# A change to a kernel

A Trainium2 kernel in Tile. Each change is traced through the code before it is run; then its result is given, and at the end why.

## The inputs

From the reference program:

~~~python
D_MODEL = 1024
BATCH = 1
SEQ = 512
DEPTH = 1
GLA_HEADS = 4
GLA_DK = 64
GLA_DV = 128
GLA_LOWRANK = 16
GLA_TAU = 16.0
GLA_CHUNK = 64
MOBA_HEADS = 8
MOBA_DH = 64
MOBA_BLOCK = 256
MOBA_TOPK = 3
MOBA_QCHUNK = 128
REL_BUCKETS = 32
REL_MAX_DIST = 128
MEM_LEN = 256
MEM_HEADS = 4
MEM_DH = 128
N_GROUPS = 4
EXPERTS_PER_GROUP = 8
N_EXPERTS = N_GROUPS * EXPERTS_PER_GROUP
TOPK_IN_GROUP = 2
D_EXPERT = 512
MOE_BLOCK = 128
EPS = 1e-6
GLA_QK = GLA_HEADS * GLA_DK
GLA_V = GLA_HEADS * GLA_DV
MOBA_W = MOBA_HEADS * MOBA_DH
MEM_W = MEM_HEADS * MEM_DH
IN_SPLITS = (GLA_QK, GLA_QK, GLA_V, GLA_V, GLA_LOWRANK, MOBA_W, MOBA_W, MOBA_W, D_MODEL, D_MODEL)
D_IN = sum(IN_SPLITS)
SPLIT_POINTS = tuple(sum(IN_SPLITS[:i + 1]) for i in range(len(IN_SPLITS) - 1))
kernel_name = 'hybrid_gla_moba_hmoe_block'
_drawn_inputs = setup_inputs
def setup_inputs(seed: int = 0) -> dict:
    key = jax.random.key(seed)
    ks = jax.random.split(key, 26)
    f32 = jnp.float32
    L = DEPTH
    def nrm(k, shape, scale):
        return jax.random.normal(k, shape, f32) * scale
    def gain(k, shape):
        return 1.0 + 0.02 * jax.random.normal(k, shape, f32)
    return {
        'x': nrm(ks[0], (BATCH, SEQ, D_MODEL), 1.0),
        'mem': nrm(ks[1], (BATCH, MEM_LEN, D_MODEL), 1.0),
        'g_mem': gain(ks[2], (D_MODEL,)),
        'rel_bias': nrm(ks[3], (REL_BUCKETS, MOBA_HEADS), 0.5),
        'g_mix': gain(ks[4], (L, D_MODEL)),
        'w_in': nrm(ks[5], (L, D_MODEL, D_IN), D_MODEL ** -0.5),
        'w_alpha_up': nrm(ks[6], (L, GLA_LOWRANK, GLA_QK), GLA_LOWRANK ** -0.5),
        'b_alpha': nrm(ks[7], (L, GLA_QK), 0.1),
        'g_gla_head': gain(ks[8], (L, GLA_HEADS, GLA_DV)),
        'w_proj_gla': nrm(ks[9], (L, GLA_V, D_MODEL), GLA_V ** -0.5),
        'w_proj_moba': nrm(ks[10], (L, MOBA_W, D_MODEL), MOBA_W ** -0.5),
        'w_out': nrm(ks[11], (L, D_MODEL, D_MODEL), D_MODEL ** -0.5),
        'g_cross': gain(ks[12], (L, D_MODEL)),
        'w_cq': nrm(ks[13], (L, D_MODEL, MEM_W), D_MODEL ** -0.5),
        'w_ckv': nrm(ks[14], (L, D_MODEL, 2 * MEM_W), D_MODEL ** -0.5),
        'w_co': nrm(ks[15], (L, MEM_W, D_MODEL), MEM_W ** -0.5),
        'g_moe': gain(ks[16], (L, D_MODEL)),
        'w_router_group': nrm(ks[17], (L, D_MODEL, N_GROUPS), D_MODEL ** -0.5),
        'b_router_group': nrm(ks[18], (L, N_GROUPS), 0.01),
        'w_router_expert': nrm(ks[19], (L, D_MODEL, N_EXPERTS), D_MODEL ** -0.5),
        'b_router_expert': nrm(ks[20], (L, N_EXPERTS), 0.01),
        'w_exp_gate': nrm(ks[21], (L, N_EXPERTS, D_MODEL, D_EXPERT), D_MODEL ** -0.5),
        'w_exp_up': nrm(ks[22], (L, N_EXPERTS, D_MODEL, D_EXPERT), D_MODEL ** -0.5),
        'w_exp_down': nrm(ks[23], (L, N_EXPERTS, D_EXPERT, D_MODEL), D_EXPERT ** -0.5),
        'g_final': gain(ks[24], (D_MODEL,)),
    }
def setup_inputs(seed=0):
    import zlib
    import numpy as np
    out = dict(_drawn_inputs(seed))
    spreads = {}
    factors = {'g_mem': 6.391,
     'g_gla_head': 3.826,
     'g_cross': 8.0,
     'b_router_group': 22.688,
     'b_router_expert': 26.8,
     'g_final': 8.145,
     'g_moe': 8.0}
    for name, (base, spread) in spreads.items():
        noise = np.random.default_rng([zlib.crc32(name.encode()), seed]).standard_normal(out[name].shape)
        drawn = base * np.exp(spread * noise) if base else spread * noise
        out[name] = __import__('jax').numpy.asarray(drawn.astype(out[name].dtype))
    for name, factor in factors.items():
        out[name] = (out[name] * factor).astype(out[name].dtype)
    return out
~~~

## The kernel

This version passes the check below. Parts that the changes do not touch are left out, as marked.

~~~python
import math
from contextlib import ExitStack
from itertools import islice
import numpy as np
import concourse.bass as bass
import concourse.tile as tile
from concourse import mybir
from concourse._compat import with_exitstack
F32 = mybir.dt.float32
F32R = mybir.dt.float32r
BF16 = mybir.dt.bfloat16
I16 = mybir.dt.int16
I32 = mybir.dt.int32
U8 = mybir.dt.uint8
U32 = mybir.dt.uint32
AF = mybir.ActivationFunctionType
ALU = mybir.AluOpType
AX = mybir.AxisListType
P = 128
T = 512
NT = T // P
D = 1024
KD = D // P
NE = 32
CAP = 64
ESTR = 512
NX = (2 * T) // CAP
MASKED = -1.0e30
LOWEST = -3.0e38
EPS = 1e-6
def _t5_buckets():
    n = np.arange(256)
    nf = np.maximum(n, 1).astype(np.float32)
    large = 16 + (np.log(nf / np.float32(16)) / np.float32(math.log(8.0)) * np.float32(16)).astype(np.int32)
    large = np.minimum(large, 31)
    return np.where(n < 16, n, large)
def _shape_constants():
    p = np.arange(P)
    tri = ((p[:, None] <= p[None, :]) & (p[:, None] // 64 == p[None, :] // 64)).astype(np.float32)
    upper = (p[:, None] < p[None, :]).astype(np.float32)
    jcode = np.array([ESTR * e + s for e in range(4) for s in range(CAP)], np.int16).view(np.float32)
    e512 = np.arange(NE, dtype=np.float32) * ESTR
    row = np.concatenate([jcode, e512, np.arange(NE, dtype=np.float32), np.arange(NX, dtype=np.float32)])
    keep = np.concatenate(
        [np.eye(P, dtype=np.float32), np.tile(row, (P, 1)), (p % CAP).astype(np.float32)[:, None]], axis=1
    )
    onehot = np.zeros((P, 256), np.float32)
    bucket = _t5_buckets()
    for u in range(256):
        onehot[bucket[255 - u], u] += 1.0
        onehot[31, u] -= 1.0
    early = np.concatenate([tri, upper, onehot], axis=1)
    return np.ascontiguousarray(keep), np.ascontiguousarray(early)
C_KEEP, C_EARLY = _shape_constants()
def bcast_rows(ap, n):
    return bass.AP(tensor=ap.tensor, offset=ap.offset, ap=[[0, P], [1, n]])
@with_exitstack
def block_kernel(ctx, tc, x, mem, g_mem, rel_bias, g_mix, w_in, w_alpha_up, b_alpha, g_gla_head, w_proj_gla,
                 w_proj_moba, w_out, g_cross, w_cq, w_ckv, w_co, g_moe, w_router_group, b_router_group,
                 w_router_expert, b_router_expert, w_exp_gate, w_exp_up, w_exp_down, g_final, c_keep, c_early,
                 out):
    nc = tc.nc
    V, S, G, PE, SY = nc.vector, nc.scalar, nc.gpsimd, nc.tensor, nc.sync
# ... lines 64 to 67 left out
    cp = ctx.enter_context(tc.tile_pool(name="cp", bufs=1))
    bp = ctx.enter_context(tc.tile_pool(name="bp", bufs=NB))
    mp = ctx.enter_context(tc.tile_pool(name="mp", bufs=MB))
    sp = ctx.enter_context(tc.tile_pool(name="sp", bufs=4))
    pp = ctx.enter_context(tc.tile_pool(name="pp", bufs=8, space=bass.MemoryType.PSUM))
    dp = ctx.enter_context(tc.tile_pool(name="dp", bufs=1, space=bass.MemoryType.DRAM))
    ctx.enter_context(tc.manual_schedule(engines=MANUAL))
    def blk(name, shape, dt=F32):
        return bp.tile([P] + list(shape), dt, tag="b", name=name)
    packed = []
    def med(name, shape, dt=F32, parts=P):
        if packed and name in ("oha", "hid"):
            return packed[0](shape)
        return mp.tile([parts] + list(shape), dt, tag="m", name=name)
    def small(name, shape, dt=F32):
        few = math.prod(shape) <= 8
        return sp.tile([P] + list(shape), dt, tag="few" if few else f"s_{name}", name=name, bufs=NS if few else 1)
    def ps(name, shape, parts=P):
        return pp.tile([parts] + list(shape), F32, tag="p", name=name)
    def cut(b):
        at = [0]
        def take(shape, dt=F32):
            size = math.prod(shape) * mybir.dt.size(dt) // 4
            o, at[0] = at[0], at[0] + size
            ap = b[:, o:at[0]]
            if dt != F32:
                ap = ap.bitcast(dt)
            return ap.rearrange("p (a b) -> p a b", b=shape[-1]) if len(shape) > 1 else ap
        return take
    def rows2(name, n, w=T, dt=F32):
        per = 1024 // w
        b = [blk(f"{name}{i}", [per, w], dt) for i in range(-(-n // per))]
        return [b[k // per][:, k % per, :] for k in range(n)]
    def hilo(name, n=KD, w=T):
        return rows2(name + "h", n, w, F32R), rows2(name + "l", n, w, F32R)
    def f(ap):
        return ap.bitcast(F32)
    def mm3(o, lh, ll, rh, rl, first, last):
        PE.matmul(o, lh, rh, start=first, stop=False)
        PE.matmul(o, lh, rl, start=False, stop=False)
        PE.matmul(o, ll, rh, start=False, stop=last)
    def mm(o, l, r, first=True, last=True, **kw):
        PE.matmul(o, l, r, start=first, stop=last, **kw)
    def tcol(t):
        return slice(t * P, (t + 1) * P)
    marks = set()
    def weave(main, fill):
        for req in main:
            if isinstance(req, str):
                while req not in marks:
                    next(fill)
            else:
                while req > 0:
                    step = next(fill, None)
                    if step is None:
                        break
                    req -= step
    def drain(*gens):
        for g in gens:
            for _ in g:
                pass
    def steps(g, n):
        for _ in range(n):
            next(g, None)
    def chain(*gens):
        for g in gens:
            yield from g
    plan, loaded, ready, used = [], [], [], [0]
    def wview(w):
        return w.rearrange("(k p) n -> p k n", p=P)
    def add_feat(w, c0, nt):
        for i in range(nt):
            plan.append((wview(w)[:, :, c0 + i * P:c0 + (i + 1) * P], KD, P))
    def add_rows(w, c0, n, kparts=(4, 4)):
        kk = 0
        for kn in kparts:
            plan.append((wview(w)[:, kk:kk + kn, c0:c0 + n], kn, n))
            kk += kn
# ... lines 146 to 166 left out
    for c in range(2):
        for q in range(2):
            plan.append((wview(w_co)[:, 2 * q:2 * q + 2, 512 * c:512 * c + 512], 2, 512))
    def split(hi, lo, src, eng=V):
        S.activation(hi, src, AF.Copy)
        eng.tensor_tensor(lo, src, f(hi), op=ALU.subtract)
    def wload(n):
        while len(loaded) < min(n, len(plan)):
            src, k, w = plan[len(loaded)]
            raw = blk("wraw", [k, w])
            SY.dma_start(raw, src)
            loaded.append(raw)
    def wsplit(n, eng=V):
        wload(n)
        while len(ready) < min(n, len(plan)):
            _, k, w = plan[len(ready)]
            hi, lo = blk("whi", [k, w], F32R), blk("wlo", [k, w], F32R)
            split(hi, lo, loaded[len(ready)], eng)
            ready.append((hi, lo))
    def wnext(k, n):
        i = used[0]
        assert plan[i][1:] == (k, n), (i, plan[i][1:], k, n)
        used[0] += 1
        wload(i + 1 + AHEAD)
        wsplit(i + 1 + SAHEAD)
        return ready[i]
    keep = cp.tile([P, C_KEEP.shape[1]], F32, name="keep")
    x_in = [blk(f"xi{t}", [D]) for t in range(NT)]
    g_row = bp.tile([1, D], F32, tag="b", name="g_row")
# ... lines 196 to 205 left out
    ident = keep[:, 0:128]
# ... lines 207 to 211 left out
    first, route = cut(blk("first", [D])), cut(blk("route", [D]))
# ... lines 213 to 220 left out
    neghalf = cp.tile([P, 4], F32, name="neghalf")
    ones_c = cp.tile([P, 1], BF16, name="ones_c")
# ... lines 223 to 230 left out
    def keep_warm(n):
        o = ps("warm", [P])
        for _ in range(n):
            mm(o, ones_b, ones_b)
# ... lines 235 to 238 left out
        g_ps = ps("gb_ps", [512])
# ... lines 240 to 255 left out
    def norm_rows(rows, gain):
        return scaled_rows(rows, rms_scale(rows), gain)
    def scaled_rows(rows, r, gain):
        xr = blk("xr", [D])
        V.scalar_tensor_tensor(xr, rows, r, gain, op0=ALU.mult, op1=ALU.mult)
        return xr
    class Feat:
        def __init__(self, name, n=KD, w=T):
            self.per = 1024 // w
            self.hb = [blk(f"{name}h{i}", [self.per, w], F32R) for i in range(n // self.per)]
            self.lb = [blk(f"{name}l{i}", [self.per, w], F32R) for i in range(n // self.per)]
            self.hi = [self.hb[k // self.per][:, k % self.per, :] for k in range(n)]
            self.lo = [self.lb[k // self.per][:, k % self.per, :] for k in range(n)]
        def put(self, k0, cols, src):
            parts = [((k0 + j) // self.per, src[:, j:j + self.per, :]) for j in range(0, src.shape[1], self.per)]
            for b, part in parts:
                S.activation(self.hb[b][:, :, cols], part, AF.Copy)
            for b, part in parts:
                V.tensor_tensor(self.lb[b][:, :, cols], part, f(self.hb[b][:, :, cols]), op=ALU.subtract)
    def to_feat(xr, dst, t, between=lambda: None):
        for h in range(2):
            if h:
                between()
            t_ps = ps("tps", [4, P])
            for j in range(4):
                PE.transpose(t_ps[:, j, :], xr[:, (4 * h + j) * P:(4 * h + j + 1) * P], ident)
            dst.put(4 * h, tcol(t), t_ps)
    def feat(o, wh, wl, xh, xl, us=0.65):
        nk = len(xh)
        for k in range(nk):
            mm3(o, wh[:, k, :], wl[:, k, :], xh[k], xl[k], k == 0, k == nk - 1)
            yield us
    def in_feat(n, evac, src, mark=None, w=T):
        for i in range(n):
            wh, wl = wnext(KD, P)
            o = ps("fo", [w])
            yield from feat(o, wh, wl, src.hi, src.lo, 0.65 * w / T)
            evac(i, o)
        marks.add(mark)
    def in_rows(n, evac, src, nt=NT, mark=None):
        acc = [ps(f"ro{t}", [n]) for t in range(nt)]
# ... lines 297 to 313 left out
    V.tensor_tensor_reduce(out=junk[:, 1], in0=x_in[0][:, 512:], in1=x_in[0][:, 512:], scale=1.0 / D, scalar=EPS,
                           op0=ALU.mult, op1=ALU.add, accum_out=ssq[:, 1:2])
# ... lines 316 to 332 left out
    used[0] = 5
# ... lines 334 to 365 left out
    tbd = dp.tile([8, P, 384], F32, name="tbd")
    tbias = []
    def load_bias():
        SY.dma_start(tbd, tb.rearrange("h (a u) -> h a u", a=1).to_broadcast([8, P, 384]))
        tbias.extend(rows2("tbias", 8, 256))
        tap = tbd[:, :, :]
        for h in range(8):
            SY.dma_start(tbias[h], bass.AP(tensor=tap.tensor, offset=tap.offset + 127 + P * 384 * h,
                                           ap=[[383, P], [1, 256]]))
    kmT, qmT, vm = [], [], []
    halves = slice(0, 64), slice(64, 128)
    def keys(i, o):
        hl = rows2(f"km{i}", 4, dt=F32R)
        for a, own in enumerate(halves):
# ... lines 380 to 383 left out
        for a, own in enumerate(halves):
# ... lines 385 to 388 left out
        for a, own in enumerate(halves):
# ... lines 390 to 393 left out
    def queries(i, o):
        rows = rows2(f"qm{i}", 2, dt=F32R)
        for a, own in enumerate(halves):
            S.activation(rows[a][own], o[own], AF.Copy, scale=0.125)
        for a, own in enumerate(halves):
            V.scalar_tensor_tensor(rows[a][halves[1 - a]], o[own], 0.125, f(rows[a][own]), op0=ALU.mult,
                                   op1=ALU.subtract)
            qmT.append(rows[a])
    def project():
        yield from in_feat(2, lambda i, o: S.activation(qk[2 + i], o, AF.Copy), hT)
        yield from in_feat(2, lambda i, o: S.activation(qk[i], o, AF.Copy, scale=0.125), hT, mark="qk")
        for j in range(2):
            yield from in_rows(256, lambda t, o: S.activation(vg[t][:, 256 * j:256 * j + 256], o, AF.Copy), hT)
        marks.add("v")
        yield from in_feat(4, keys, hT)
        yield from in_feat(4, queries, hT)
        vm.extend(rows2("vm", NT))
        for j in range(2):
            yield from in_rows(256, lambda t, o: S.activation(vm[t][:, 256 * j:256 * j + 256], o, AF.Copy), hT)
    gla_out = []
    def gla():
# ... lines 415 to 443 left out
        def c3(ap):
            return ap.rearrange("p (c t) -> p c t", t=64)
# ... lines 446 to 497 left out
        for t in range(NT):
            G.tensor_tensor(rg[t], rg[t], ghb, op=ALU.mult)
        def finish(t, ot):
            t_ps = ps("ogt", [4, P])
            for h in range(4):
                PE.transpose(t_ps[:, h, :], ot[:, h, :], ident)
            og.put(0, tcol(t), t_ps)
# ... lines 505 to 544 left out
    def gates():
        for z in (zg, zm):
            z.extend(rows2("z", 8))
            yield from in_feat(8, lambda i, o: S.activation(z[i], o, AF.Copy), hT)
    def moba():
        def scores(hp, i):
            L = (i + 1) * P
# ... lines 552 to 575 left out
        def normalise(i, res):
            for pr, sm in res:
                if i > 1:
                    V.tensor_tensor(sm[:, 0:1], sm[:, 0:1], sm[:, 1:2], op=ALU.add)
                ri = small("ri", [1])
                V.reciprocal(ri, sm[:, 0:1])
                V.tensor_scalar(pr[:, 0:(i + 1) * P], pr[:, 0:(i + 1) * P], ri, None, op0=ALU.mult)
        def transposed(i, res):
            pts = []
            for pr, _ in res:
                t_ps = ps("ptp", [i + 1, P])
                for j in range(i + 1):
                    PE.transpose(t_ps[:, j, :], pr[:, tcol(j)], ident)
                pt = med("pt", [i + 1, P])
                S.activation(pt, t_ps, AF.Copy)
                pts.append(pt)
            return pts
        def values(hp, i, pts, o_ps):
            for j in range(i + 1):
                for half in range(2):
                    h = 2 * hp + half
                    sl = slice(64 * half, 64 * half + 64)
                    mm(o_ps[sl, tcol(i)], vm[j][:, h * 64:(h + 1) * 64], pts[half][:, j, :], j == 0, j == i,
                       skip_group_check=True)
        items = [(hp, i) for hp in range(4) for i in range(NT)]
        prev, o_ps = None, {}
        def finish(hp, i, pts):
            if i == 0:
                o_ps[hp] = ps("mo_ps", [T])
            values(hp, i, pts, o_ps[hp])
            if i == NT - 1:
                split(om.hi[hp], om.lo[hp], o_ps[hp])
# ... lines 608 to 654 left out
    def out_half(c):
        wos = [wnext(2, 512) for q in range(4)]
        def part(o, t, ks):
            for k in ks:
                mm3(o, mT.hi[k][:, tcol(t)], mT.lo[k][:, tcol(t)], wos[k // 2][0][:, k % 2, :],
                    wos[k // 2][1][:, k % 2, :], k == 0, k == KD - 1)
# ... lines 661 to 689 left out
    def queries(h, o):
        split(qc[0][h], qc[1][h], o)
        if h == 1:
            S.activation(small("warm", [1]), neghalf[:, 0:1], AF.Exp)
        wsplit(used[0] + QW[h])
# ... lines 695 to 707 left out
    gcol = cp.tile([P, KD], F32, name="gcol")
# ... lines 709 to 714 left out
    gfeat = cp.tile([P, KD], F32, name="gfeat")
    V.tensor_copy(gfeat.rearrange("p (q j) -> p j q", j=2), gps2)
    V.tensor_tensor(wr, wr, gcol.rearrange("p (k a) -> p k a", a=1).to_broadcast([P, KD, 40]), op=ALU.mult)
    SC = 1.0 / math.sqrt(128.0)
# ... lines 719 to 723 left out
    def c_scores(t):
        sc_c[t] = [ps("cs_ps", [2, 256]) for hh in range(2)]
        for h in range(4):
            mm3(sc_c[t][h // 2][:, h % 2, :], qc[0][h][:, tcol(t)], qc[1][h][:, tcol(t)], kc[0][:, h, :], kc[1][:, h, :],
                True, True)
# ... lines 729 to 740 left out
    def c_normalise(t):
        for pr, sm in pr_c[t]:
            ri = small("ri2", [2])
            V.reciprocal(ri, sm)
            for a in range(2):
                V.tensor_scalar(pr[:, a, :], pr[:, a, :], ri[:, a:a + 1], None, op0=ALU.mult)
    def c_transpose(t):
        pt_c[t] = ptc = blk("ptc", [4, 2, P])
        for hh, (pr, _) in enumerate(pr_c.pop(t)):
            t_ps = ps("ptc_ps", [4, P])
            for a in range(2):
                for j in range(2):
                    PE.transpose(t_ps[:, 2 * a + j, :], pr[:, a, tcol(j)], ident)
            S.activation(ptc[:, 2 * hh:2 * hh + 2].rearrange("p a j q -> p (a j) q"), t_ps, AF.Copy)
    def c_values(t):
        ptc = pt_c.pop(t)
        o_ps = ps("co_ps", [4, P])
        for h in range(4):
            for j in range(2):
                mm(o_ps[:, h, :], vc[:, j, tcol(h)], ptc[:, h, j, :], j == 0, j == 1)
        oc[t] = med("och", [4, P], F32R), med("ocl", [4, P], F32R)
        split(*oc[t], o_ps)
# ... lines 763 to 775 left out
    def c_residual(t, c):
        xs = x_sb[t][:, 512 * c:512 * c + 512]
        V.tensor_tensor(xs, x2o.pop((t, c)), xs, op=ALU.add)
        junk = med("sqj", [512])
        S.activation(junk, xs, AF.Square, scale=1.0 / math.sqrt(D), accum_out=ssq[t][:, c:c + 1])
    def c_feat(t, h):
        t_ps = ps("hx_ps", [4, P])
        for j in range(4):
            PE.transpose(t_ps[:, j, :], x_sb[t][:, (4 * h + j) * P:(4 * h + j + 1) * P], ident)
        S.activation(hx[t][:, 4 * h:4 * h + 4, :], t_ps, AF.Copy)
    def c_logits(t):
        l_ps = ps("l_ps", [40])
        for k in range(KD):
            mm(l_ps, hx[t][:, k, :], wr[:, k, :], k == 0, k == KD - 1)
        V.scalar_tensor_tensor(lg[:, t, :], l_ps, r2[t], rbias, op0=ALU.mult, op1=ALU.add)
    def c_scale(t):
        ms = small("ms", [1])
        V.scalar_tensor_tensor(ms, ssq[t][:, 0:1], EPS, ssq[t][:, 1:2], op0=ALU.add, op1=ALU.add)
        r2[t] = small("rr", [1])
        G.tensor_tensor(r2[t], ms, neghalf[:, 0:1], op=ALU.pow)
    def paired(x):
        return x.rearrange("a (q p j) -> a q j p", p=P, j=2)
    def c_high(t):
        S.activation(xrh[t].rearrange("a (q j p) -> a q j p", p=P, j=2), paired(x_sb[t]), AF.Copy, scale=r2[t])
    def c_low(t):
        for q in range(KD // 2):
            h = slice(2 * q * P, 2 * (q + 1) * P)
            lo, hi = (x[t][:, h].rearrange("a (j p) -> a j p", j=2) for x in (xrl, xrh))
            V.scalar_tensor_tensor(lo, x_sb[t][:, h].rearrange("a (p j) -> a j p", j=2), r2[t], f(hi), op0=ALU.mult,
                                   op1=ALU.subtract)
    def load_gate_up(e):
        for q in range(4):
            for w in (w_exp_gate, w_exp_up):
                b = blk("we", [2, 512])
                SY.dma_start(b, wexp(w, e, 2 * q, 2 * q + 2))
                yield b
    def load_down(e):
        for q in range(4):
            b = blk("we", [D])
            SY.dma_start(b.rearrange("p (k n) -> p k n", k=1), wexp(w_exp_down, e, q, q + 1))
            yield b
    experts = [chain(load_gate_up(e), load_down(e)) for e in range(NE)]
    blocks = [[] for _ in range(NE)]
    eloads = [0]
    def eload(n):
        while eloads[0] < min(n, 12 * NE):
            e = eloads[0] // 12
            blocks[e].append(next(experts[e]))
            eloads[0] += 1
    def wexp(w, e, k0, k1):
        rows = w[0][e] if isinstance(e, int) else w[0][e].rearrange("a k n -> (a k) n")
        return rows[k0 * P:k1 * P, :].rearrange("(p k) n -> p k n", p=P)
    def rt(name, shape, dt=F32):
        return cp.tile([P] + list(shape), dt, name="rt_" + name)
    def bc(ap, shape):
        return ap.to_broadcast([P] + shape)
    gl = lg[:, :, 0:4]
    top = [route([NT, 8]) for i in range(3)]
    gm, m1, m2 = (m[:, :, 0:1] for m in top)
    OH = [route([NT, NE]) for i in range(2)]
    OHb = rt("OHb", [NT, NE], BF16)
    code = rt("code", [NT, 2])
    def first_max(i, vals, t):
        V.max(top[i][:, t, :], vals)
        at = small("at", [8], U32)
        V.max_index(at, top[i][:, t, :], vals)
        pos = small("pos", [1])
        V.tensor_copy(pos, at[:, 0:1])
        return pos
# ... lines 845 to 856 left out
    def c_code(t):
        rk_ps = ps("rk_ps", [NE])
        mm(rk_ps, ones_b, e4, True, False)
        for s in range(t):
            mm(rk_ps, ones_b, OHb[:, s, :], False, False)
        mm(rk_ps, upper, OHb[:, t, :], False, True)
        for i in range(2):
            junk = small("rkj", [NE])
            V.tensor_tensor_reduce(out=junk, in0=rk_ps, in1=OH[i][:, t, :], scale=1.0, scalar=0.0, op0=ALU.mult,
                                   op1=ALU.add, accum_out=code[:, t, i:i + 1])
    def tile_hots(oh, rel, t, ns, a=None):
        a = med("oha", [ns]) if a is None else a
        V.tensor_scalar(a, jc[:, 0:ns], rel[:, t, 0:1], None, op0=ALU.is_equal)
        V.scalar_tensor_tensor(oh[:, t, :], jc[:, 0:ns], rel[:, t, 1:2], a, op0=ALU.is_equal, op1=ALU.add)
    def c_gather_part(t, kk, q):
        for a in range(2):
            mm(g0[kk][:, a, :], (xrh, xrl)[q][t][:, tcol(2 * kk + a)], oh[:, t, :], t == 0 and a == 0 and q == 0,
               t == NT - 1 and q == 1, skip_group_check=True)
    def c_gather(t, kks=range(KD // 2)):
        for kk in kks:
            if t == 0:
                g0[kk] = ps("g_ps", [2, 4 * CAP])
            for q in range(2):
                if not (t == NT - 1 and q == 0):
                    c_gather_part(t, kk, q)
            if t == NT - 1:
                k = 2 * kk
                S.activation(xT[k], g0[kk][:, 0, :], AF.Copy, scale=gfeat[:, k:k + 1])
                V.tensor_scalar(xT[k + 1], g0[kk][:, 1, :], gfeat[:, k + 1:k + 2], None, op0=ALU.mult)
    ge, gs, ex, den = (route([NT, n]) for n in (4, 1, 1, 1))
    wts = rt("wts", [NT, 2])
    sid = rt("sid", [NE])
    cw = []
    def c_weights():
        V.tensor_tensor(ge, gl, bc(gm, [NT, 4]), op=ALU.subtract)
        V.tensor_tensor(ex, m2, m1, op=ALU.subtract)
        S.activation(ge, ge, AF.Exp)
        S.activation(ex, ex, AF.Exp)
        V.tensor_reduce(gs, ge, axis=AX.X, op=ALU.add)
        V.scalar_tensor_tensor(den, ex, 1.0, gs, op0=ALU.add, op1=ALU.mult)
        V.reciprocal(wts[:, :, 0:1], den)
        V.tensor_tensor(wts[:, :, 1:2], wts[:, :, 0:1], ex, op=ALU.mult)
        V.tensor_scalar(sid, e512, pslot, None, op0=ALU.add)
    def c_bcast():
        cw.extend((med("codes", [2, T], I16), blk("wts", [2, T])))
        for q, src in enumerate((code, wts)):
            for i in range(2):
                b_ps = ps("cb_ps", [T])
                for t in range(NT):
                    PE.transpose(b_ps[:, tcol(t)], bc(src[:, t, i:i + 1], [P]), ident)
                S.activation(cw[q][:, i, :], b_ps, AF.Copy)
                yield
    g0, oh = {}, blk("oh", [NT, 4 * CAP], F32R)
    xT = rows2("xT", KD, 4 * CAP)
# ... lines 911 to 920 left out
    wco.extend(wnext(2, 512) for _ in range(2))
# ... lines 922 to 926 left out
    wco.extend(wnext(2, 512) for _ in range(2))
# ... lines 928 to 978 left out
    def spill_list():
        ct_ps = ps("ct_ps", [NE])
        for t in range(NT):
            mm(ct_ps, ones_b, OHb[:, t, :], t == 0, t == NT - 1)
        extra = rt("extra", [NE])
        V.tensor_scalar(extra, ct_ps, float(CAP), None, op0=ALU.is_gt)
        for j in range(2, T // CAP):
            V.scalar_tensor_tensor(extra, ct_ps, float(CAP * j), extra, op0=ALU.is_gt, op1=ALU.add)
        yield
        cum = [rt(f"cum{i}", [NE]) for i in range(2)]
        V.tensor_copy(cum[0], extra)
        for j in range(5):
            src, dst, w = cum[j % 2], cum[(j + 1) % 2], 1 << j
            V.tensor_copy(dst[:, 0:w], src[:, 0:w])
            V.tensor_tensor(dst[:, w:NE], src[:, w:NE], src[:, 0:NE - w], op=ALU.add)
        cum = cum[1]
        yield
        le = med("le", [NX, NE])
        cum_b = bc(cum.rearrange("p (a n) -> p a n", a=1), [NX, NE])
        V.tensor_tensor(le, cum_b, bc(ix.rearrange("p (x a) -> p x a", a=1), [NX, NE]), op=ALU.is_le)
        xe = rt("xe", [NX])
        V.tensor_reduce(xe, le, axis=AX.X, op=ALU.add)
        yield
        V.tensor_tensor(le, cum_b, le, op=ALU.mult)
        xb = rt("xb", [NX])
        V.tensor_reduce(xb, le, axis=AX.X, op=ALU.max)
        yield
        V.tensor_tensor(xb, ix, xb, op=ALU.subtract)
        V.tensor_scalar(xb, xb, 1.0, float(CAP), op0=ALU.add, op1=ALU.mult)
        V.scalar_tensor_tensor(xb, xe, float(ESTR), xb, op0=ALU.mult, op1=ALU.add)
        xi = rt("xi", [1 + NX], I32)
        V.tensor_copy(xi[:, 0:1], cum[:, NE - 1:NE])
        V.tensor_scalar(xi[:, 1:1 + NX], xe, float(NE - 1), None, op0=ALU.min)
        spilled.extend((xi, xb))
    def group_hots(g):
        rel = small("rel", [NT, 2])
        V.tensor_scalar(rel, code, -float(4 * ESTR * g), None, op0=ALU.add)
        oh = blk("oh", [NT, 4 * CAP], F32R)
        for t in range(NT):
            tile_hots(oh, rel, t, 4 * CAP)
        return oh
    def gather(oh, xT, ns):
        for k in range(KD):
            o = ps("g_ps", [ns])
            for t in range(NT):
                for q, src in enumerate((xrh, xrl)):
                    mm(o, src[t][:, tcol(k)], oh[:, t, :], t == 0 and q == 0, t == NT - 1 and q == 1)
            S.activation(xT[k], o, AF.Copy, scale=gfeat[:, k:k + 1])
            yield
    def slot_rows(codes):
        ot = med("ot", [T], F32R)
        oa = ps("oa", [T])
        V.tensor_scalar(oa, cw[0][:, 0, :], codes, None, op0=ALU.is_equal)
        V.scalar_tensor_tensor(ot, cw[0][:, 1, :], codes, oa, op0=ALU.is_equal, op1=ALU.add)
        ws = small("ws", [2])
        for i in range(2):
            V.scalar_tensor_tensor(oa, cw[0][:, i, :], codes, cw[1][:, i, :], op0=ALU.is_equal, op1=ALU.mult,
                                   accum_out=ws[:, i:i + 1])
        V.tensor_tensor(ws[:, 0:1], ws[:, 0:1], ws[:, 1:2], op=ALU.add)
        return ot, ws
    def gate_up(g_ps, k, xk, w):
        for c in range(2):
            for q in range(2):
                mm(g_ps[64 * c:64 * c + 64, q, :], xk, w[2 * (k // 2) + q][:, k % 2, 256 * c:256 * c + 256],
                   k == 0 and q == 0, k == KD - 1, skip_group_check=True)
    def hidden(g_ps, ws):
        hid = med("hid", [4, P])
        row = hid[:, 0:2, :].rearrange("p a b -> p (a b)")
        S.activation(row, g_ps[:, 0, :], AF.Silu)
        V.scalar_tensor_tensor(row, row, ws[:, 0:1], g_ps[:, 1, :], op0=ALU.mult, op1=ALU.mult)
        return hid
    def hidden_t(hid):
        t_ps = ps("ht_ps", [2, P])
        for a in range(2):
            PE.transpose(t_ps[:, a, :], hid[:, a, :], ident)
        S.activation(hid[:, 2:4, :], t_ps, AF.Copy)
        return hid[:, 2:4, :]
    def down(hid_t, w):
        y_ps = [ps("y_ps", [512]) for c in range(2)]
        for ft in range(4):
            for c in range(2):
                mm(y_ps[c][64 * c:64 * c + 64], hid_t[:, ft % 2, 64 * (ft // 2):64 * (ft // 2) + 64],
                   w[8 + ft][:, 512 * c:512 * c + 512], ft == 0, ft == 3, skip_group_check=True)
        ys = [med("ys", [512], F32R) for c in range(2)]
        for c in range(2):
            ho, lo = slice(64 * c, 64 * c + 64), slice(64 - 64 * c, 128 - 64 * c)
            S.activation(ys[c][ho], y_ps[c][ho], AF.Copy)
            V.tensor_tensor(ys[c][lo], y_ps[c][ho], f(ys[c][ho]), op=ALU.subtract)
        return ys
    def combine(ot, ys):
        for t in range(NT):
            for c in range(2):
                o = ps("c_ps", [512])
                mm(o, ot[:, tcol(t)], ys[c])
                xs = x_sb[t][:, 512 * c:512 * c + 512]
                V.tensor_tensor(xs, o, xs, op=ALU.add)
                yield t, c
    def overflow(xi, xb):
        n_extra = nc.values_load(xi[0:1, 0:1], min_val=0, max_val=NX - 1,
                                 skip_runtime_bounds_check_because="2 T assignments fill fewer than NX whole blocks")
        with tc.For_i(0, n_extra, 1, iteration_sync='staggered') as i:
            e = nc.sync.value_load(xi[0:1, bass.ds(i + 1, 1)], min_val=0, max_val=NE - 1)
            packed.append(cut(blk("loop", [D])))
            w = list(load_gate_up(bass.ds(e, 1)))
            base = small("base", [1])
            V.tensor_copy(base, xb[:, bass.ds(i, 1)])
            rel = small("relx", [NT, 2])
            V.tensor_scalar(rel, code, base, None, op0=ALU.subtract)
            codes = small("codes", [1])
            V.tensor_tensor(codes, pslot, base, op=ALU.add)
            oh, part, xT = blk("oh", [NT, CAP], F32R), med("oha", [CAP]), rows2("xT", KD, CAP)
            for t in range(NT):
                tile_hots(oh, rel, t, CAP, part)
            drain(gather(oh, xT, CAP))
            ot, ws = slot_rows(codes)
            g_ps = ps("gu_ps", [2, 256])
            for k in range(KD):
                gate_up(g_ps, k, xT[k], w)
            w += load_down(bass.ds(e, 1))
            drain(combine(ot, down(hidden_t(hidden(g_ps, ws)), w)))
            packed.clear()
    acc = {}
    def x_half(t, c):
        return x_sb[t][:, 512 * c:512 * c + 512]
    def preload(parts):
        for t, c in parts:
            acc[t, c] = ps("c_ps", [512])
            mm(acc[t, c], ident, x_half(t, c), True, False)
    bcast, slot, spill = c_bcast(), None, spill_list()
    comb, gat = iter(()), iter(())
    xT_next, oh_next = None, None
    for e in range(NE):
        w = blocks[e]
        if e == SPILL_AT:
            drain(comb)
            eload(12 * e + PRE[4])
            overflow(*spilled)
        eload(12 * e + 12 + PRE[3 if e < 4 else 5][e % 4])
        if e % 4 == 0 and e:
            xT = xT_next
        g_ps = ps("gu_ps", [2, 256])
        s0 = (e % 4) * CAP
        for k in range(KD):
            gate_up(g_ps, k, xT[k][:, s0:s0 + CAP], w)
            if e == 0 and k >= BC_AT:
                next(bcast, None)
                if k == BC_AT + 3:
                    slot = slot_rows(sid[:, 0:1])
            if e == NE - 1:
                steps(comb, LAST_COMB[k])
            elif k >= KD - COMB[e % 4][0]:
                next(comb, None)
        if e % 4 == GAT_AT and e + 4 - GAT_AT < NE:
            xT_next = rows2("xT", KD, 4 * CAP)
            gat = gather(oh_next, xT_next, 4 * CAP)
        hid = hidden(g_ps, slot[1])
        last = iter(PRELOAD if e == NE - 1 else ())
        if e == NE - 1:
            drain(comb)
        steps(comb, COMB[e % 4][1])
        preload(islice(last, LAST_PRE[0]))
        steps(gat, GATS[e % 4][0])
        hid_t = hidden_t(hid)
        drain(comb)
        preload(islice(last, LAST_PRE[1]))
        steps(gat, GATS[e % 4][1])
        ot = slot[0]
        if e + 1 < NE:
            slot = slot_rows(sid[:, e + 1:e + 2])
        ys = down(hid_t, w)
        preload(last)
        comb = combine(ot, ys)
        if e % 4 == OH_AT and e + 4 - OH_AT < NE:
            oh_next = group_hots(e // 4 + 1)
        if e >= 4:
            next(spill, None)
    gf = blk("gf", [D])
    SY.dma_start(gf, bcast_rows(g_final, D))
    x3, ssq = {}, [small("ss2", [2]) for t in range(NT)]
    def last_product(t, c):
        o = acc.get((t, c)) or ps("c_ps", [512])
        mm(o, ot[:, tcol(t)], ys[c], (t, c) not in acc)
        x3[t, c] = o
    def last_sum(t, c):
        if (t, c) not in acc:
            xs = x_half(t, c)
            V.tensor_tensor(xs, x3[t, c], xs, op=ALU.add)
            x3[t, c] = xs
    def square(t, c):
        S.activation(blk("sqj", [512]), x3[t, c], AF.Square, scale=1.0 / math.sqrt(D), accum_out=ssq[t][:, c:c + 1])
    def scale(t):
        ms = small("ms", [1])
        V.scalar_tensor_tensor(ms, ssq[t][:, 0:1], EPS, ssq[t][:, 1:2], op0=ALU.add, op1=ALU.add)
        r = small("rr", [1])
        G.tensor_tensor(r, ms, neghalf[:, 0:1], op=ALU.pow)
        return r
    def finish(t, c, r):
        gain = gf[:, 512 * c:512 * c + 512]
        o = xg.get((t, c))
        if o:
            S.activation(o, o, AF.Copy, scale=r)
        else:
            o = blk("xo", [512])
            V.scalar_tensor_tensor(o, x3[t, c], r, gain, op0=ALU.mult, op1=ALU.mult)
        SY.dma_start(out[tcol(t), 512 * c:512 * c + 512], o)
    xg = {}
    for c in range(2):
# ... lines 1186 to 1210 left out
    for t in (2, 3):
        for c in range(2):
            finish(t, c, r[t])
OH_AT, GAT_AT, GATS = 1, 2, ((0, 0), (0, 0), (2, 2), (2, 2))
COMB = ((3, 3), (3, 3), (5, 2), (5, 2))
LAST_COMB, LAST_PRE = (0, 0, 2, 2, 2, 2, 0, 0), (1, 1)
PRELOAD = (0, 0), (0, 1), (1, 0), (1, 1)
ON_POOL = ()
MEM_AT, WOS = (0, 1), {5: 4, 6: 4}
LATE = [], [], range(4)
BC_AT = 2
GF = (2.0, 8.0)
KDUP = "SV"
QW = (0, 3, 4, 4)
NB = 48
WARM = (14, 12)
SPILL_AT = 28
AHEAD, SAHEAD = 4, 2
FILL = (4, 3), (5, 3), (5, 4), (5, 4)
MANUAL = None
PRE = (8, 16, 16, (22, 20, 18, 16), 12, (15, 15, 15, 13))
MB = 6
NS = 24
_INS = ['x', 'mem', 'g_mem', 'rel_bias', 'g_mix', 'w_in', 'w_alpha_up', 'b_alpha', 'g_gla_head', 'w_proj_gla',
        'w_proj_moba', 'w_out', 'g_cross', 'w_cq', 'w_ckv', 'w_co', 'g_moe', 'w_router_group', 'b_router_group',
        'w_router_expert', 'b_router_expert', 'w_exp_gate', 'w_exp_up', 'w_exp_down', 'g_final']
_OUTS = [((1, 512, 1024), 'float32')]
def kernel(**inputs):
    import concourse.bacc as _bacc
    import concourse.tile as _tile
    from concourse.bass_utils import run_bass_kernel_spmd as _run
    nc = _bacc.Bacc("TRN2", target_bir_lowering=False, num_devices=1)
    arrays, args = {}, []
    named = [(name, np.ascontiguousarray(inputs[name])) for name in _INS]
    for name, a in named + [("c_keep", C_KEEP), ("c_early", C_EARLY)]:
        arrays[f"in_{name}_dram"] = a
        args.append(nc.dram_tensor(f"in_{name}_dram", a.shape, mybir.dt.from_np(a.dtype), kind="ExternalInput").ap())
    for i, (shape, dtype) in enumerate(_OUTS):
        dt = mybir.dt.from_np(np.dtype(dtype))
        args.append(nc.dram_tensor(f"out_{i}_dram", shape, dt, kind="ExternalOutput").ap())
    with _tile.TileContext(nc) as tc:
# ... lines 1252 to 1255 left out
~~~

## The check

Each version is built for the chip and then run in the instruction-level simulator with its race detector on. The run must end, and the outputs must be finite and agree with the reference within bounds. A version can fail by a data race, a semaphore race, a deadlock, NaN or inf, wrong values, a read of memory that it has not written, or a refusal by the build. The simulator fills memory that was never written with NaN and refuses most reads of bytes that still belong to an earlier tile. Tile gives a tile its slot at its first write; tiles of one tag take their slots in the order in which the code first writes them, while other ready work may be reordered; a deadlock over slots is found when the kernel is built.

## Change 1, to the kernel above

~~~diff
--- before.py
+++ after.py
@@ -42,7 +42,7 @@
     e512 = np.arange(NE, dtype=np.float32) * ESTR
     row = np.concatenate([jcode, e512, np.arange(NE, dtype=np.float32), np.arange(NX, dtype=np.float32)])
     keep = np.concatenate(
-        [np.eye(P, dtype=np.float32), np.tile(row, (P, 1)), (p % CAP).astype(np.float32)[:, None]], axis=1
+        [np.eye(P, dtype=np.float32), np.tile(row, (P, 1)), (ESTR * (p // CAP) + p % CAP).astype(np.float32)[:, None]], axis=1
     )
     onehot = np.zeros((P, 256), np.float32)
     bucket = _t5_buckets()
@@ -74,10 +74,7 @@
     ctx.enter_context(tc.manual_schedule(engines=MANUAL))
     def blk(name, shape, dt=F32):
         return bp.tile([P] + list(shape), dt, tag="b", name=name)
-    packed = []
     def med(name, shape, dt=F32, parts=P):
-        if packed and name in ("oha", "hid"):
-            return packed[0](shape)
         return mp.tile([parts] + list(shape), dt, tag="m", name=name)
     def small(name, shape, dt=F32):
         few = math.prod(shape) <= 8
@@ -814,13 +811,22 @@
             b = blk("we", [D])
             SY.dma_start(b.rearrange("p (k n) -> p k n", k=1), wexp(w_exp_down, e, q, q + 1))
             yield b
-    experts = [chain(load_gate_up(e), load_down(e)) for e in range(NE)]
     blocks = [[] for _ in range(NE)]
     eloads = [0]
+    def load_pairs():
+        for p in range(NE // 2):
+            pair = 2 * p, 2 * p + 1
+            for loads, n in ((load_gate_up, 2), (load_down, 1)):
+                each = [loads(e) for e in pair]
+                for q in range(4):
+                    for e, load in zip(pair, each):
+                        for b in islice(load, n):
+                            blocks[e].append(b)
+                            yield
+    pair_loads = load_pairs()
     def eload(n):
         while eloads[0] < min(n, 12 * NE):
-            e = eloads[0] // 12
-            blocks[e].append(next(experts[e]))
+            next(pair_loads)
             eloads[0] += 1
     def wexp(w, e, k0, k1):
         rows = w[0][e] if isinstance(e, int) else w[0][e].rearrange("a k n -> (a k) n")
@@ -1025,51 +1031,51 @@
                     mm(o, src[t][:, tcol(k)], oh[:, t, :], t == 0 and q == 0, t == NT - 1 and q == 1)
             S.activation(xT[k], o, AF.Copy, scale=gfeat[:, k:k + 1])
             yield
-    def slot_rows(codes):
-        ot = med("ot", [T], F32R)
-        oa = ps("oa", [T])
-        V.tensor_scalar(oa, cw[0][:, 0, :], codes, None, op0=ALU.is_equal)
-        V.scalar_tensor_tensor(ot, cw[0][:, 1, :], codes, oa, op0=ALU.is_equal, op1=ALU.add)
-        ws = small("ws", [2])
-        for i in range(2):
-            V.scalar_tensor_tensor(oa, cw[0][:, i, :], codes, cw[1][:, i, :], op0=ALU.is_equal, op1=ALU.mult,
+    def slot_rows(codes, n=P):
+        ot, oa = med("ot", [T], F32R)[0:n], med("oa", [T])[0:n]
+        c0, c1 = (cw[0][0:n, i, :] for i in range(2))
+        V.tensor_scalar(oa, c0, codes, None, op0=ALU.is_equal)
+        V.scalar_tensor_tensor(ot, c1, codes, oa, op0=ALU.is_equal, op1=ALU.add)
+        ws = small("ws", [2])[0:n]
+        for i, c in enumerate((c0, c1)):
+            V.scalar_tensor_tensor(oa, c, codes, cw[1][0:n, i, :], op0=ALU.is_equal, op1=ALU.mult,
                                    accum_out=ws[:, i:i + 1])
         V.tensor_tensor(ws[:, 0:1], ws[:, 0:1], ws[:, 1:2], op=ALU.add)
         return ot, ws
-    def gate_up(g_ps, k, xk, w):
+    def gate_up(gu, k, xk, ws):
+        for q in range(2):
+            for x, w, own in zip(xk, ws, halves):
+                mm(gu[q][own], x, w[2 * (k // 2) + q][:, k % 2, :], k == 0, k == KD - 1, skip_group_check=True)
+    def hidden(gu, ws, n=P):
+        hid = med("hid", [4, P])[0:n]
+        row = hid.rearrange("p a b -> p (a b)")
+        S.activation(row, gu[0][0:n], AF.Silu)
+        V.scalar_tensor_tensor(row, row, ws[:, 0:1], gu[1][0:n], op0=ALU.mult, op1=ALU.mult)
+        return hid
+    def hidden_t(hid, n=P):
+        t_ps = ps("ht_ps", [4, n])
+        for a in range(4):
+            PE.transpose(t_ps[:, a, :], hid[:, a, :], ident[0:n, 0:n])
+        hid_t = med("hid_t", [4, n])
+        S.activation(hid_t, t_ps, AF.Copy)
+        return hid_t
+    def down(y_ps, hid_t, ft, ws):
         for c in range(2):
-            for q in range(2):
-                mm(g_ps[64 * c:64 * c + 64, q, :], xk, w[2 * (k // 2) + q][:, k % 2, 256 * c:256 * c + 256],
-                   k == 0 and q == 0, k == KD - 1, skip_group_check=True)
-    def hidden(g_ps, ws):
-        hid = med("hid", [4, P])
-        row = hid[:, 0:2, :].rearrange("p a b -> p (a b)")
-        S.activation(row, g_ps[:, 0, :], AF.Silu)
-        V.scalar_tensor_tensor(row, row, ws[:, 0:1], g_ps[:, 1, :], op0=ALU.mult, op1=ALU.mult)
-        return hid
-    def hidden_t(hid):
-        t_ps = ps("ht_ps", [2, P])
-        for a in range(2):
-            PE.transpose(t_ps[:, a, :], hid[:, a, :], ident)
-        S.activation(hid[:, 2:4, :], t_ps, AF.Copy)
-        return hid[:, 2:4, :]
-    def down(hid_t, w):
-        y_ps = [ps("y_ps", [512]) for c in range(2)]
-        for ft in range(4):
-            for c in range(2):
-                mm(y_ps[c][64 * c:64 * c + 64], hid_t[:, ft % 2, 64 * (ft // 2):64 * (ft // 2) + 64],
-                   w[8 + ft][:, 512 * c:512 * c + 512], ft == 0, ft == 3, skip_group_check=True)
-        ys = [med("ys", [512], F32R) for c in range(2)]
-        for c in range(2):
-            ho, lo = slice(64 * c, 64 * c + 64), slice(64 - 64 * c, 128 - 64 * c)
-            S.activation(ys[c][ho], y_ps[c][ho], AF.Copy)
-            V.tensor_tensor(ys[c][lo], y_ps[c][ho], f(ys[c][ho]), op=ALU.subtract)
-        return ys
+            for i, (w, own) in enumerate(zip(ws, halves)):
+                mm(y_ps[c][own], hid_t[:, ft, 64 * i:64 * i + 64], w[8 + ft][:, 512 * c:512 * c + 512], ft == 0,
+                   ft == 3, skip_group_check=True)
+    def rows_hilo(y, n=P):
+        parts = med("yh", [512], F32R)[0:n], med("yl", [512], F32R)[0:n]
+        split(*parts, y[0:n])
+        return parts
+    def product(o, ot, t, y, first=True):
+        for i in range(2):
+            mm(o, ot[:, tcol(t)], y[i], first and i == 0, i == 1)
     def combine(ot, ys):
         for t in range(NT):
-            for c in range(2):
+            for c, y in ys.items():
                 o = ps("c_ps", [512])
-                mm(o, ot[:, tcol(t)], ys[c])
+                product(o, ot, t, y)
                 xs = x_sb[t][:, 512 * c:512 * c + 512]
                 V.tensor_tensor(xs, o, xs, op=ALU.add)
                 yield t, c
@@ -1078,8 +1084,6 @@
                                  skip_runtime_bounds_check_because="2 T assignments fill fewer than NX whole blocks")
         with tc.For_i(0, n_extra, 1, iteration_sync='staggered') as i:
             e = nc.sync.value_load(xi[0:1, bass.ds(i + 1, 1)], min_val=0, max_val=NE - 1)
-            packed.append(cut(blk("loop", [D])))
-            w = list(load_gate_up(bass.ds(e, 1)))
             base = small("base", [1])
             V.tensor_copy(base, xb[:, bass.ds(i, 1)])
             rel = small("relx", [NT, 2])
@@ -1090,13 +1094,19 @@
             for t in range(NT):
                 tile_hots(oh, rel, t, CAP, part)
             drain(gather(oh, xT, CAP))
-            ot, ws = slot_rows(codes)
-            g_ps = ps("gu_ps", [2, 256])
+            ot, ws = slot_rows(codes[0:CAP], CAP)
+            gu, w, load = [ps("gu_ps", [512]) for q in range(2)], [], load_gate_up(bass.ds(e, 1))
             for k in range(KD):
-                gate_up(g_ps, k, xT[k], w)
-            w += load_down(bass.ds(e, 1))
-            drain(combine(ot, down(hidden_t(hidden(g_ps, ws)), w)))
-            packed.clear()
+                if k % 2 == 0:
+                    w.extend(islice(load, 2))
+                gate_up(gu, k, xT[k:k + 1], [w])
+            hid_t = hidden_t(hidden(gu, ws, CAP), CAP)
+            y_ps, load = [ps("y_ps", [512]) for c in range(2)], load_down(bass.ds(e, 1))
+            for ft in range(4):
+                w.extend(islice(load, 1))
+                down(y_ps, hid_t, ft, [w])
+            for c in range(2):
+                drain(combine(ot, {c: rows_hilo(y_ps[c], CAP)}))
     acc = {}
     def x_half(t, c):
         return x_sb[t][:, 512 * c:512 * c + 512]
@@ -1104,60 +1114,65 @@
         for t, c in parts:
             acc[t, c] = ps("c_ps", [512])
             mm(acc[t, c], ident, x_half(t, c), True, False)
+    NP = NE // 2
     bcast, slot, spill = c_bcast(), None, spill_list()
     comb, gat = iter(()), iter(())
-    xT_next, oh_next = None, None
-    for e in range(NE):
-        w = blocks[e]
-        if e == SPILL_AT:
-            drain(comb)
-            eload(12 * e + PRE[4])
+    xT_next = None
+    for p in range(NP):
+        w = blocks[2 * p:2 * p + 2]
+        used = 24 * p
+        if p == NP - 1:
+            eload(12 * NE)
             overflow(*spilled)
-        eload(12 * e + 12 + PRE[3 if e < 4 else 5][e % 4])
-        if e % 4 == 0 and e:
+        eload(used + DEPTH)
+        if p % 2 == 0 and p:
             xT = xT_next
-        g_ps = ps("gu_ps", [2, 256])
-        s0 = (e % 4) * CAP
+        gu = [ps("gu_ps", [512]) for q in range(2)]
+        s0 = (p % 2) * P
         for k in range(KD):
-            gate_up(g_ps, k, xT[k][:, s0:s0 + CAP], w)
-            if e == 0 and k >= BC_AT:
+            gate_up(gu, k, [xT[k][:, s0 + CAP * i:s0 + CAP * i + CAP] for i in range(2)], w)
+            if k % 2:
+                eload(used + DEPTH + 2 * (k + 1))
+            if p == 0 and k >= BC_AT:
                 next(bcast, None)
                 if k == BC_AT + 3:
                     slot = slot_rows(sid[:, 0:1])
-            if e == NE - 1:
+                    oh_next = group_hots(1)
+            if p == NP - 1:
                 steps(comb, LAST_COMB[k])
-            elif k >= KD - COMB[e % 4][0]:
-                next(comb, None)
-        if e % 4 == GAT_AT and e + 4 - GAT_AT < NE:
+        if p % 2 == 0 and p + 2 < NP:
             xT_next = rows2("xT", KD, 4 * CAP)
             gat = gather(oh_next, xT_next, 4 * CAP)
-        hid = hidden(g_ps, slot[1])
-        last = iter(PRELOAD if e == NE - 1 else ())
-        if e == NE - 1:
-            drain(comb)
-        steps(comb, COMB[e % 4][1])
-        preload(islice(last, LAST_PRE[0]))
-        steps(gat, GATS[e % 4][0])
+        hid = hidden(gu, slot[1])
+        last = iter(PRELOAD if p == NP - 1 else ())
+        gs = 4 if p + 2 < NP else 0
+        steps(gat, min(gs, 1))
+        steps(comb, 2 if gs else 4)
         hid_t = hidden_t(hid)
+        for i in range(3):
+            steps(gat, min(gs, 1))
+            steps(comb, 2)
         drain(comb)
-        preload(islice(last, LAST_PRE[1]))
-        steps(gat, GATS[e % 4][1])
         ot = slot[0]
-        if e + 1 < NE:
-            slot = slot_rows(sid[:, e + 1:e + 2])
-        ys = down(hid_t, w)
-        preload(last)
+        if p + 1 < NP:
+            slot = slot_rows(sid[:, 2 * p + 2:2 * p + 3])
+        if p % 2 and p + 3 < NP:
+            oh_next = group_hots((p + 3) // 2)
+        if p >= 2:
+            next(spill, None)
+        y_ps = [ps("y_ps", [512]) for c in range(2)]
+        for ft in range(4):
+            down(y_ps, hid_t, ft, w)
+            eload(used + DEPTH + 16 + 2 * (ft + 1))
+            preload(islice(last, 1))
+        ys = {c: rows_hilo(y_ps[c]) for c in range(2)}
         comb = combine(ot, ys)
-        if e % 4 == OH_AT and e + 4 - OH_AT < NE:
-            oh_next = group_hots(e // 4 + 1)
-        if e >= 4:
-            next(spill, None)
     gf = blk("gf", [D])
     SY.dma_start(gf, bcast_rows(g_final, D))
     x3, ssq = {}, [small("ss2", [2]) for t in range(NT)]
     def last_product(t, c):
         o = acc.get((t, c)) or ps("c_ps", [512])
-        mm(o, ot[:, tcol(t)], ys[c], (t, c) not in acc)
+        product(o, ot, t, ys[c], (t, c) not in acc)
         x3[t, c] = o
     def last_sum(t, c):
         if (t, c) not in acc:
@@ -1211,9 +1226,7 @@
     for t in (2, 3):
         for c in range(2):
             finish(t, c, r[t])
-OH_AT, GAT_AT, GATS = 1, 2, ((0, 0), (0, 0), (2, 2), (2, 2))
-COMB = ((3, 3), (3, 3), (5, 2), (5, 2))
-LAST_COMB, LAST_PRE = (0, 0, 2, 2, 2, 2, 0, 0), (1, 1)
+LAST_COMB = (0, 0, 0, 2, 0, 2, 0, 0)
 PRELOAD = (0, 0), (0, 1), (1, 0), (1, 1)
 ON_POOL = ()
 MEM_AT, WOS = (0, 1), {5: 4, 6: 4}
@@ -1222,14 +1235,14 @@
 GF = (2.0, 8.0)
 KDUP = "SV"
 QW = (0, 3, 4, 4)
-NB = 48
+NB = 44
 WARM = (14, 12)
-SPILL_AT = 28
+DEPTH = 24
 AHEAD, SAHEAD = 4, 2
 FILL = (4, 3), (5, 3), (5, 4), (5, 4)
 MANUAL = None
-PRE = (8, 16, 16, (22, 20, 18, 16), 12, (15, 15, 15, 13))
-MB = 6
+PRE = (8, 16, 16)
+MB = 21
 NS = 24
 _INS = ['x', 'mem', 'g_mem', 'rel_bias', 'g_mix', 'w_in', 'w_alpha_up', 'b_alpha', 'g_gla_head', 'w_proj_gla',
         'w_proj_moba', 'w_out', 'g_cross', 'w_cq', 'w_ckv', 'w_co', 'g_moe', 'w_router_group', 'b_router_group',
@@ -1239,7 +1252,7 @@
     import concourse.bacc as _bacc
     import concourse.tile as _tile
     from concourse.bass_utils import run_bass_kernel_spmd as _run
-    nc = _bacc.Bacc("TRN2", target_bir_lowering=False, num_devices=1)
+    nc = _bacc.Bacc("TRN2", target_bir_lowering=False, num_devices=1, dynamic_dma_scratch_size=1024)
     arrays, args = {}, []
     named = [(name, np.ascontiguousarray(inputs[name])) for name in _INS]
     for name, a in named + [("c_keep", C_KEEP), ("c_early", C_EARLY)]:
~~~

### Trace

**Step 1. The hunks in order.**
- `_shape_constants`: the last `keep` column becomes `ESTR * (p // CAP) + p % CAP`; width unchanged.
- `packed` is removed, so `med` always takes tag "m".
- `load_pairs` replaces `experts`: tag "b" tiles, order over two experts.
- `slot_rows`: `oa` moves from PSUM tag "p" to SBUF tag "m"; gains `n`.
- `gate_up`, `hidden`, `hidden_t`, `down`, `rows_hilo`, `product`, `combine`: two experts share a tile, one per 64-partition half.
- `overflow`: streams weights, uses 64 rows.
- Main loop: 16 pairs; `used` is rebound; spill, gather and hots are rescheduled.
- `last_product` takes a hi/lo pair.
- Constants: NB 44, MB 21, DEPTH 24, PRE shortened, scratch size 1024.

**Step 2. Space.** Pool "b" falls from 48·4096 = 196608 to 44·4096 = 180224 bytes. Tag "m" slots are 2048 bytes (`[4, P]` fp32, `[T]` fp32, `[2, T]` I16), so 6·2048 = 12288 becomes 21·2048 = 43008. The two sum to 208896 before and 223232 after, growth 14336. If the scratch argument counts bytes per partition and was 16384, it releases 15360. The balance is 1024 bytes better than a version that fitted, and cp and sp gain no tag. The Trainium skill's SBUF page gives 224 KiB active less a 16 KiB SWDGE descriptor carveout. The printed DMAs are issued from SY, which is HWDGE and keeps no ring there. Whether an unprinted line issues a DMA from GpSimd cannot be seen.

**Step 3. Slot codes.** `sid = e512 + pslot`. For pair p, `sid[:, 2p:2p+1]` is 1024p + s on partitions 0-63 and 1024p + 512 + s on 64-127, the codes of experts 2p and 2p+1. Pair 15 uses column 30. In `overflow`, `codes[0:CAP]` has p // 64 = 0, so it equals base + s. Both agree.

**Step 4. Weight order.** For pair 0, gate/up: q = 0 appends two to expert 0, then two to expert 1, up to q = 3; then eight down tiles alternate. Each `blocks[e]` is gate0, up0, ..., gate3, up3, down0..3. `w[2 * (k // 2) + q]` and `w[8 + ft]` match. That is 24 yields a pair and 384 overall, equal to `12 * NE`. At k = 0 all 24 tiles of pair p have been requested by `eload(used + DEPTH)`.

**Step 5. Does rebinding `used` break a closure?** `used = 24 * p` turns the list of `wnext` into an int. The last plan entries are w_co, taken by `wco.extend(wnext(2, 512) ...)` before the loop. No printed line calls `wnext` or `wsplit` afterwards. Harmless on what is printed.

**Step 6. PSUM flags.** `gu[0]` and `gu[1]` are separate banks. The start at k = 0 is issued once for partitions 0-63 and once for 64-127. `first_mm` clears a bank only over the written quadrants, so neither half clears the other. The old `k == 0 and q == 0` was needed for two q in one bank; here each q has its own. `down` has the same form with `ft == 0`. Contraction is 128 rows in both halves, so one row tile is used. Outputs are 512 fp32, one bank.

**Step 7. Arithmetic and shapes.** `hid[:, a, :]` holds features 128a + b; its transpose puts b on partitions, matching down rows `ft * 128 + p`. For n = 64 the transpose takes [64,128] and `ident[0:64, 0:64]`, filling `t_ps[:, a, :]` on 128 partitions; all four a are written before the copy. `rows_hilo` writes hi with ScalarE and lo with VectorE from one PSUM input. `product` adds hi then lo under one 0/1 `ot`: the old sum, without duplicate slot rows. In overflow ot and y both have 64 partitions. All VectorE SBUF operands start at partition 0, so the quadrant error of a staggered loop does not arise.

**Step 8. `slot_rows` in time.** `next(bcast)` runs at k = 2, 3, 4, 5. The fourth writes `cw[1][:, 1]`, then k = 5 calls `slot_rows`. All four rows are written first. `group_hots(1)` follows and defines `oh_next` before the gather of p = 0.

**Step 9. Gather schedule.** p = 0 and p = 1 each take 1 + 3 = 4 steps, eight evacuations, before p = 2 takes `xT_next`. Hots: p = 1 gives group 2, used at p = 2; p = 11 gives group 7, used at p = 12; p = 13 gives none. At p = 13, 15 < 16 still allows four steps. For odd p, `s0 = 128` reaches columns 128-255. Complete.

**Step 10. Combine and spill.** `combine` has eight yields, drained before `comb` is rebound. Spill needs five nexts, p = 2..6, well before p = 15. At p = 15 the combine of pair 14 is pending across `overflow`; both add to `x_sb` and addition commutes. Preloads come after `drain(comb)`, so they read finished x.

**Step 11. Can tag "b" deadlock with 44?** In the loop each `eload` after a k or an ft follows the matmuls that free as many tiles: after k = 1 four are free, four requested; after each ft, two. So 24 weights live. Visible residents are x_sb 4, xrh 4, xrl 4, wts 1, xT 2 = 15. oh and xT_next add 3: 42. At overflow: 24 + 15 + oh + xT = 41, and once the gather frees oh, xT plus two weights is 42. Each later pair waits on `gate_up` of the earlier, already issuable. One or two unseen residents would still fit. Earlier phases with fewer slots (gla, moba, keys) lie partly in left-out lines and cannot be totalled.

**Step 12. Tag "m" and PSUM.** Across overflow: codes, slot ot, old ot, four hi/lo rows = 7; the loop adds at most 9, so 16 of 21. PSUM at the end: y_ps 2 and preload 4 make 6; after y is split, four further c_ps make 8. Each predecessor's reader depends only on tiles already placed.

**Step 13. PRE.** Indices 3 to 5 had their printed uses in the removed lines; the unprinted prefetch calls may use 0 to 2, which are kept.

**Step 14. Weighing.** No fault follows from the printed lines. Riskiest is the early phase on 44 slots, unseen, followed by the smaller scratch. The riskiest new access is the two-half accumulation in `gu[q][own]`, closed by `k == 0` on separate quadrants. The forecast is a pass.

Verdict before the run: it passes the check (chance of passing: 77 in 100).

### Result

The version deadlocked.

~~~text
DeadlockException: Deadlock detected!
Tile oh_8119 (needed by I-8092, BassTileLoopBlock from kernel.py::1085) is waiting for a slot of tag 'b' of pool 'bp' (bufs=44); only 39 of that tag's slots are held (by we_7937, we_7939, we_7941, we_7943, we_7953, we_7955, we_7957, we_7959, we_7969, we_7971, we_7973, we_7975, we_7985, we_7987, we_7989, we_7991, we_8049, we_8051, we_8057, we_8059, we_8065, we_8067, we_8073, we_8075, wts_5018, x0_3020, x1_3021, x2_3022, x3_3023, xT0_7595, xT1_7596, xrh0_4067, xrh1_4068, xrh2_4069, xrh3_4070, xrl0_4071, xrl1_4072, xrl2_4073, xrl3_4074), but this control-flow block can't start until as many are f [cut]
If the tiles on a line above must be live at the same time, raise bufs= for their tag or give some of them another tag.
  line 1264, in kernel: with _tile.TileContext(nc) as tc:
~~~

## Trying a fix

Loop block I-8092 cannot open with 39 of the 44 'b' slots held: 24 `we`, `wts`, four `x`, two `xT`, four `xrh`, four `xrl`. The message is cut at the number wanted, but five free are too few. Step 11 counted tiles live together inside the loop. The block likely reserves a slot per tile it makes: `oh`, `xT`, eight gate/up and four down, 14 in all, so 53. The change set this off by calling `overflow` with both experts' 24 weights of pair 15 loaded, and NB at 44. The repair must leave 14 free. After `hidden` of pair 15, its 16 gate/up tiles and two `xT` are spent: 8 + 13 + 14 = 35. Moving the call there keeps the prefetch; nine more slots would need 36864 bytes.

~~~diff
--- before.py
+++ after.py
@@ -1122,7 +1122,4 @@
         w = blocks[2 * p:2 * p + 2]
         used = 24 * p
-        if p == NP - 1:
-            eload(12 * NE)
-            overflow(*spilled)
         eload(used + DEPTH)
         if p % 2 == 0 and p:
@@ -1145,4 +1142,6 @@
             gat = gather(oh_next, xT_next, 4 * CAP)
         hid = hidden(gu, slot[1])
+        if p == NP - 1:
+            overflow(*spilled)
         last = iter(PRELOAD if p == NP - 1 else ())
         gs = 4 if p + 2 < NP else 0
~~~

With 21 'b' slots held, 23 are free for the 14 wanted. In tag "m", codes, two `ot`, four hi/lo rows and `hid` make 8, and the loop's nine give 17 of 21. `hidden` has read both `gu` tiles, so PSUM can be empty at the loop; preloads still follow it and the drained combine. Additions to `x_sb` commute. The remaining risk is a hidden fault, such as the smaller scratch or an unprinted resident. A pass is likely. Chance of passing: 82 in 100.

The patched version passed the check.

The run confirms that the move frees enough slots; it was not run on a chip. It does not fix the demand at 14. "Reserves a slot per tile it makes" cannot hold uncapped: the body makes 21 tiles of the eight-slot pool `pp`. Demand lies above five and at most 23. The patch cures the fault for the check, keeps the prefetch, and gives up only the unbroken passage from `hidden` to `hidden_t` in pair 15.

## Why change 1 failed

A `For_i` block is placed as one unit, and by the message it cannot start until enough slots of the tag are free. Tiles whose readers have to come after the block cannot give theirs up before it. That was the state of all the prefetched weights at the old place of `overflow(*spilled)`.

How many slots the block wants is known only within limits. It may be the body's peak, with weight DMAs that, behind the first writes of `oh` and `xT`, need just `e` and a free slot running ahead, or a count capped at the pool's size.

The kernel before was protected by a shorter prefetch: at `SPILL_AT` it held about 28 of 48 slots, 13 of them weights, and left 20 for a body of at most 15.

On a chip. The build stops while the instructions are being ordered, so no program exists and nothing reaches a chip.

The trace in hindsight. Step 11 went wrong. It counted the held tiles correctly (24 + 15) but then wrote "once the gather frees oh, xT plus two weights is 42". That assumes, unchecked, that the block may start with only what its tiles need when taken in code order. Nothing printed holds the later `SY.dma_start` calls back to two weights at a time.

Setting the five free slots against the fourteen tiles that the body creates would have exposed the risk. So would comparing with the old place of `overflow(*spilled)`, where about 20 were free. Step 12 did set the loop's full set of nine against tag `m`, but the same test was not made for tag `b`. Asking which held tiles are still unread at the call would also have shown the place that the patched version uses, after `hidden`. Step 14 then named the early phases and the scratch as the riskiest places.

To carry over. When tiles are held across a Tile `For_i` because their readers come after it, and a change holds more of them, lowers `bufs` or enlarges the body, subtract the held slots of the tag from `bufs` and compare the rest with all the tiles of the tag that the body creates, up to the pool's size, not only with what the body may hold at once.
